# A change to a kernel

A Trainium2 kernel in Tile. Each change is traced through the code before it is run; then its result is given, and at the end why.

## The inputs

From the reference program:

~~~python
D_MODEL = 1024
BATCH = 1
SEQ = 1024
DEPTH = 2
NORM_EPS = 1e-6
GDN_HEADS = 4
GDN_HEAD_DIM = 128
GDN_WIDTH = GDN_HEADS * GDN_HEAD_DIM
GDN_CHUNK = 64
CONV_WIDTH = 4
GDN_COLS = 4 * GDN_WIDTH + 2 * GDN_HEADS
RWKV_HEADS = 8
RWKV_HEAD_DIM = 64
RWKV_WIDTH = RWKV_HEADS * RWKV_HEAD_DIM
DECAY_LORA = 64
AAA_LORA = 64
GATE_LORA = 128
RWKV_COLS = 3 * RWKV_WIDTH + DECAY_LORA + AAA_LORA + GATE_LORA
RWKV_GN_EPS = 64e-5
MIX_WIDTH = GDN_WIDTH + RWKV_WIDTH
LRU_WIDTH = D_MODEL
LRU_BLOCKS = 4
LRU_BLOCK = LRU_WIDTH // LRU_BLOCKS
LRU_C = 8.0
D_FF = -(-8 * D_MODEL // (3 * 256)) * 256
kernel_name = 'hybrid_gdn_rwkv7_rglru_block'
~~~

The reference program's inputs, by name, type and shape:

~~~text
x: float32 [1, 1024, 1024]
c: float32 [1, 1024]
norm_pre: float32 [2, 2, 1024]
norm_post: float32 [2, 2, 1024]
ada_w: float32 [2, 2, 1024, 3072]
ada_b: float32 [2, 2, 3072]
ffn_w_gate: float32 [2, 1024, 2816]
ffn_w_up: float32 [2, 1024, 2816]
ffn_w_down: float32 [2, 2816, 1024]
mix_w_in: float32 [1, 1024, 3848]
mix_w_out: float32 [1, 1024, 1024]
gdn_conv_w: float32 [1, 4, 1536]
gdn_a_log: float32 [1, 4]
gdn_dt_bias: float32 [1, 4]
gdn_norm_w: float32 [1, 128]
rwkv_mu: float32 [1, 1792]
rwkv_w0: float32 [1, 512]
rwkv_w2: float32 [1, 64, 512]
rwkv_a0: float32 [1, 512]
rwkv_a2: float32 [1, 64, 512]
rwkv_g2: float32 [1, 128, 512]
rwkv_k_k: float32 [1, 512]
rwkv_k_a: float32 [1, 512]
rwkv_r_k: float32 [1, 8, 64]
rwkv_ln_w: float32 [1, 512]
rwkv_ln_b: float32 [1, 512]
lru_w_in: float32 [1, 1024, 2048]
lru_conv_w: float32 [1, 4, 1024]
lru_conv_b: float32 [1, 1024]
lru_wa: float32 [1, 4, 256, 256]
lru_ba: float32 [1, 1024]
lru_wx: float32 [1, 4, 256, 256]
lru_bx: float32 [1, 1024]
lru_lambda: float32 [1, 1024]
lru_w_out: float32 [1, 1024, 1024]
~~~

## The kernel

This version passes the check below. Parts that the changes do not touch are left out, as marked.

~~~python
import math
from contextlib import ExitStack
from itertools import chain, cycle
import numpy as np
import concourse.bass as bass
import concourse.tile as tile
from concourse import mybir
from concourse._compat import with_exitstack
F32 = mybir.dt.float32
F32R = mybir.dt.float32r
F16 = mybir.dt.float16
BF16 = mybir.dt.bfloat16
AF = mybir.ActivationFunctionType
ALU = mybir.AluOpType
PSUM = bass.MemoryType.PSUM
DRAM = bass.MemoryType.DRAM
T, D, DFF = 1024, 1024, 2816
KD = D // 128
NF = DFF // 128
NORM_EPS = 1e-6
GN_EPS = 64e-5
EXPM05 = math.exp(-0.5)
PEK = (1, 3, 5, 7)
MIX0 = 12
FIRST_BG = 2
AHEAD = 6
COUNTS = ((33, 24, 13), (25, 28, 25))
F_BANKS = ("mm", "mm", "es", "sb", "sa", "sa", "sa", "sb")
M_BANKS = ("mm", "mm", "es", "sa", "mm", "mm", "es", "sa")
G_TAGS = ("p",) * 6 + ("s1",) * 4 + ("cy",) * 6 + ("ar",) * 2 + ("s2",) * 2 + ("e",) * 2
RSCALE = 1024.0
NC32 = 832
G_LEVELS = 7
R_LEVELS = 6
# ... lines 35 to 57 left out
class Block:
    def __init__(self, ctx, tc, a, out):
        self.ctx, self.tc, self.nc, self.a, self.out = ctx, tc, tc.nc, a, out
        self.n = 0
        self.run()
    def nm(self, s):
        self.n += 1
        return f"{s}_{self.n}"
    def pool(self, name, space=None):
        if space is None:
            return self.ctx.enter_context(self.tc.tile_pool(name=name, bufs=1))
        return self.ctx.enter_context(self.tc.tile_pool(name=name, bufs=1, space=space))
    def t(self, tag, shape, dt=F32, bufs=None):
        return self.pools[tag][0].tile(list(shape), dt, name=self.nm(tag), tag=tag, bufs=bufs or self.pools[tag][1])
    def tags(self, pool, **bufs):
        for k, b in bufs.items():
            self.pools[k] = (pool, b)
    def mm(self, out, lhsT, rhs, start=True, stop=True, more=False):
        self.nc.tensor.matmul(out, lhsT=lhsT, rhs=rhs, start=start, stop=stop, skip_group_check=more)
    def tr(self, out, in_, n=128):
        self.nc.tensor.transpose(out, in_, self.ident[:n, :n])
    def act(self, out, in_, func, bias=0.0, scale=1.0, accum_out=None):
        if accum_out is not None:
            return self.nc.scalar.activation(out, in_, func, bias=bias, scale=scale, accum_out=accum_out)
        return self.nc.scalar.activation(out, in_, func, bias=bias, scale=scale)
    def split(self, full, tag, eng=None):
        hi, lo = self.pair(tag)
        self.nc.vector.tensor_copy(hi, full)
        (eng or self.nc.vector).tensor_tensor(lo, full, hi, ALU.subtract)
        return hi, lo
    def rsqrt(self, ps, scale, eps_col, tag="e"):
        n = ps.shape[-1]
        s = self.t(tag, [128, n])
        self.act(s, ps, AF.Identity, bias=eps_col, scale=scale)
        y = self.t(tag, [128, n])
        self.act(y, s, AF.Abs_reciprocal_sqrt)
        q = self.t(tag, [128, n])
        self.act(q, y, AF.Square)
        self.nc.vector.scalar_tensor_tensor(s, s, -0.5, q, ALU.mult, ALU.mult)
        self.nc.vector.scalar_tensor_tensor(q, s, 1.5, y, ALU.add, ALU.mult)
        return q
    def load_w(self, w, c0, nk=KD, n=128, tag=None):
        nc = self.nc
        step = 512 // n
        out = []
        for k0 in range(0, nk, step):
            m = min(step, nk - k0)
            wf = self.t(next(self.wtags), [128, step, n])[:, :m]
            nc.sync.dma_start(wf, w[k0 * 128:(k0 + m) * 128, c0:c0 + n].rearrange("(k p) c -> p k c", p=128))
            wh = self.t(tag or "wh", [128, step, n], F32R)[:, :m]
            wl = self.t(tag or "wl", [128, step, n], F32R)[:, :m]
            nc.scalar.copy(wh, wf)
            (nc.gpsimd if self.pool_lo and (self.pool_lo > 1 or k0) else nc.vector).tensor_tensor(wl, wf, wh, ALU.subtract)
            out += [(wh[:, k], wl[:, k]) for k in range(m)]
        return out
    def now(self, steps):
        while True:
            try:
                next(steps)
            except StopIteration as e:
                return e.value
    def together(self, tasks):
# ... lines 120 to 130 left out
        return out
    def gemm_fm(self, ps, w, xs):
        self.now(self.gemm_steps(ps, w, xs))
    def gemm_steps(self, ps, w, xs):
        nk = len(xs)
        for k in range(nk):
            (wh, wl), (xh, xl) = w[k], xs[k]
            self.mm(ps, wh, xh, start=(k == 0), stop=False)
            self.mm(ps, wh, xl, start=False, stop=False)
            self.mm(ps, wl, xh, start=False, stop=(k == nk - 1))
            yield
    def run(self):
        nc, a = self.nc, self.a
        self.pools = {}
        self.bg = iter(())
        self.abufs = iter(())
        self.wtags = cycle(("wf",))
        self.pool_lo = False
        self.c = self.pool("const")
        main = self.pool("main")
        self.tags(main, wf=2, wh=3, wl=3, ht=16, yx=9, sm1=6, ss=8, e=8, jk=1)
        psum = self.pool("psum", PSUM)
        self.tags(psum, mm=2, es=1, sa=3, sb=2)
        x1, x2, x3, mT = [self.dram(n) for n in ("x1", "x2", "x3", "mT")]
        self.gd = self.dram("gd", 2 * NF * 2 * 128, 512)
        with ExitStack() as self.ctx:
            self.tags(self.pool("start"), a0=6, k0=12, k1=1, wab=1)
            E = mybir.EngineType
            with self.tc.manual_schedule(engines={E.DVE, E.PE}):
                hs, AB, others = self.start()
            others()
            self.setup_constants()
            self.mixer_params(a["mix_w_in"][0])
        with ExitStack() as self.ctx:
            self.tags(self.pool("work"), p=12, ar=2, s1=8, cy=12, s2=4, st=2, gb=2, ad=4)
            rest = self.ctx
            with ExitStack() as self.ctx:
# ... lines 168 to 171 left out
            self.layers(hs, AB, x1, x2, x3, late)
    def deepen(self):
        self.abufs = cycle((self.g2, self.w2a2, self.k16v))
        self.wtags = cycle(("wf",) * 2 + ("wd",) * 6)
    def pair(self, tag):
        if tag == "ar":
            u = self.t(tag, [128, 2, 512], F32R)
            return u[:, 0], u[:, 1]
        return self.t(tag, [128, 512], F32R), self.t(tag, [128, 512], F32R)
    def tick(self, n=1):
        for _ in range(n):
            next(self.bg, None)
    def drain(self):
        for _ in self.bg:
            pass
    def dram(self, name, n=T, m=D):
        return self.ctx.enter_context(self.tc.tile_pool(name="d" + name, bufs=1, space=DRAM)).tile([n, m], F32, name=name)
    def setup_constants(self):
        nc, a, c = self.nc, self.a, self.c
        k16 = c.tile([128, NC16], F16, name="k16")
        for j in range(0, NC16, 512):
            n = min(512, NC16 - j)
            st = self.t("k0", [128, 512])
            nc.sync.dma_start(st[:, :n], a["consts"][:, NC32 + j:NC32 + j + n])
# ... lines 196 to 203 left out
    def setup_columns(self):
# ... lines 205 to 208 left out
        k32 = c.tile([128, 448], F32, name="k32")
        nc.sync.dma_start(k32[:, 0:128], a["consts"][:, 0:128])
        nc.sync.dma_start(k32[:, 128:448], a["consts"][:, 512:NC32])
        kr = c.tile([128, 384], F32R, name="kr")
# ... lines 213 to 216 left out
        ks = c.tile([128, 192], F32, name="ks")
# ... lines 218 to 220 left out
        dv = c.tile([128, 48], F32, name="dv")
# ... lines 222 to 227 left out
        sc = c.tile([128, 8], F32, name="sc")
        self.act(sc, pcc[:, 0:8], AF.Silu)
        self.sc = sc
        s1 = self.t("k0", [128, 128])
# ... lines 232 to 234 left out
        s2 = self.t("k0", [128, 128])
# ... lines 236 to 247 left out
        s3 = self.t("k0", [128, 128])
# ... lines 249 to 254 left out
        cols = c.tile([128, 288], F32, name="cols")
# ... lines 256 to 259 left out
        for i, v in enumerate((4 * NORM_EPS, 512 * NORM_EPS ** 2, NORM_EPS, GN_EPS)):
            nc.vector.memset(dv[:, 32 + i:33 + i], v)
            self.eps[v] = dv[:, 32 + i:33 + i]
        def first():
            self.tr(pc[:, 0:128], s1)
            nc.vector.tensor_copy(cols[:, 0:128], pc[:, 0:128])
# ... lines 266 to 299 left out
    def softplus(self, x, n):
        nc = self.nc
        y = self.t("sm1", [128, n])
        self.act(y, x, AF.Abs)
        self.act(y, y, AF.Exp, scale=-1.0)
        l = self.softplus_rest(y, n)
        nc.vector.scalar_tensor_tensor(l, x, 0.0, l, ALU.max, ALU.add)
        return l
    def start(self):
        nc = self.nc
        first, others, small = self.setup_columns()
        ab = self.c.tile([128, 24], F32, name="ab00")
        A, B = ab[:, 16:24], ab[:, 0:8]
        xs, ss = [], []
        x = self.a["x"][0]
        def squares(t):
            xs.append(self.load_x(x, t))
            ss.append(self.t("sm1", [128, 2]))
            for j in range(2):
                self.square_sum(xs[t][j], ss[t][:, j:j + 1])
        def scaled(t):
            r = self.rstd(ss[t])
            for u in xs[t]:
                self.act(u, u, AF.Copy, scale=r)
# ... lines 324 to 328 left out
        accs, pts, sums, hs = {}, {}, {}, []
# ... lines 330 to 345 left out
        def total(cb):
            acc, row, _ = accs.pop(cb)
            sums[cb] = self.ada_total(acc, row)
        def put(cb):
            self.ada_put(ab, sums.pop(cb), cb, 0, 0)
        def turn(k):
            pts[k] = self.turned_x(xs, k, ("mm", "sb"))
        def finish(ks):
            for k in ks:
                full = self.modulated(pts.pop(k), A, B, k)
                hs.append(self.split(full, "ht", nc.gpsimd if k % 2 else None))
# ... lines 357 to 380 left out
    def ada_add(self, acc, st, k):
        if k == 0:
            self.nc.vector.tensor_scalar(acc, st, self.sc[:, 0:1], 0.0, ALU.mult, ALU.add)
        else:
            self.nc.vector.scalar_tensor_tensor(acc, st, self.sc[:, k:k + 1], acc, ALU.mult, ALU.add)
    def ada_total(self, acc, row=None):
        ps = self.t("es", [128, 512])
        for m in range(4):
            sl = slice(m * 128, (m + 1) * 128)
            self.mm(ps[:, m:m + 1], acc[:, sl], self.ones[:, 0:1], stop=row is None)
            if row is not None:
                self.mm(ps[:, m:m + 1], row[0:1, sl], self.ones[0:1, 0:1], start=False)
        return ps
    def ada_put(self, ab, ps, cb, l, s):
        nc = self.nc
        nb = self.adab(l, s)
        nc.vector.tensor_tensor(ab[:, cb * 4:cb * 4 + 4], ps[:, 0:4], nb[:, cb * 4:cb * 4 + 4], ALU.add)
        if cb in (2, 3):
            o = 4 * cb - 8
            nc.vector.scalar_tensor_tensor(ab[:, 16 + o:20 + o], ab[:, 8 + o:12 + o], 1.0, self.pre(l, s)[:, o:o + 4], ALU.add, ALU.mult)
    def ada_steps(self, l, s, tag, blocks, res, gtag):
        nc, a = self.nc, self.a
        w = a["ada_w"][l, s]
        if 0 in blocks:
            ab = self.c.tile([128, 24], F32, name=f"ab{l}{s}")
        res["G"] = []
        for cb in blocks:
            acc = self.t(tag, [128, 512])
            for k in range(KD):
                st = next(self.abufs, None)
                if st is None:
                    st = self.t(tag, [128, 512])
                nc.sync.dma_start(st, w[k * 128:(k + 1) * 128, cb * 512:(cb + 1) * 512])
                self.ada_add(acc, st, k)
                yield
            if cb < 4:
                self.ada_put(ab, self.ada_total(acc), cb, l, s)
                if cb == 3:
                    res["A"], res["B"] = ab[:, 16:24], ab[:, 0:8]
            else:
                ps = self.t("es", [128, 512])
                o = (cb - 4) * 512
                br = self.t(tag, [128, 512])
                nc.sync.dma_start(br[0:1], a["ada_b"][l, s:s + 1, 2048 + o:2560 + o])
                nc.vector.tensor_tensor(acc[0:1], acc[0:1], br[0:1], ALU.add)
                self.mm(ps, self.ones, acc)
                wp = self.t(tag, [128, 512])
                nc.sync.dma_start(wp, a["norm_post"][l, s, o:o + 512].partition_broadcast(128))
                g = self.t(gtag, [128, 512])
                nc.vector.tensor_tensor(g, ps, wp, ALU.mult)
                res["G"].append(g)
            yield
    def load_x(self, x, t, tag="yx"):
        out = []
        for j in range(2):
            u = self.t(tag, [128, 512])
            self.nc.sync.dma_start(u, x[t * 128:(t + 1) * 128, j * 512:(j + 1) * 512])
            out.append(u)
        return out
    def rstd(self, ss):
        nc = self.nc
        r = self.t("sm1", [128, 1])
        nc.vector.tensor_tensor(r, ss[:, 0:1], ss[:, 1:2], ALU.add)
        nc.vector.tensor_scalar(r, r, 1.0 / D, NORM_EPS, ALU.mult, ALU.add)
        nc.gpsimd.tensor_tensor(r, r, self.mhalf[:, 0:1], ALU.pow)
        return r
    def square_sum(self, x, col):
        self.act(self.t("jk", [128, 512], BF16), x, AF.Square, accum_out=col)
    def normed(self, x, h):
        nc = self.nc
        xs = []
        for t in range(4):
            u = self.load_x(x, 4 * h + t)
            ss = self.t("sm1", [128, 2])
            for j in range(2):
                self.square_sum(u[j], ss[:, j:j + 1])
            r = self.rstd(ss)
            for j in range(2):
                nc.vector.tensor_scalar(u[j], u[j], r, 0.0, ALU.mult, ALU.add)
            xs.append(u)
        return xs
    def turned_x(self, xs, k, banks=("mm",)):
        ps = self.t(banks[k % len(banks)], [128, 512])
        for t in range(4):
            self.tr(ps[:, t * 128:(t + 1) * 128], xs[t][k // 4][:, (k % 4) * 128:(k % 4) * 128 + 128])
        return ps
    def modulated(self, ps, A, B, k):
        full = self.t("e", [128, 512])
        self.act(full, ps, AF.Identity, bias=B[:, k:k + 1], scale=A[:, k:k + 1])
        return full
    def to_h(self, xs, A, B):
        return [self.split(self.modulated(self.turned_x(xs, k), A, B, k), "ht") for k in range(KD)]
    def prenorm(self, x, h, A, B):
        return self.to_h(self.normed(x, h), A, B)
    def down(self, lhs, w, h, x_in, x_out, Gb, banks, xtag="yx", last=False, aside=None):
        nc = self.nc
        nk = w.shape[0] // 128
        ss = [self.t("ss", [128, 2]) for _ in range(4)]
        ys = [[None, None] for _ in range(4)]
        xs = None
        def prod(ps, g, w, t, k):
            (gh, gl), (wh, wl) = g, w
            sl = slice(t * 128, (t + 1) * 128)
            self.mm(ps, gh[:, sl], wh, start=(k == 0), stop=False)
            self.mm(ps, gh[:, sl], wl, start=False, stop=False)
            self.mm(ps, gl[:, sl], wh, start=False, stop=(k == nk - 1))
        def scaled(t, half):
            self.square_sum(ps[t], ss[t][:, half:half + 1])
            y = self.t("yx", [128, 512])
            nc.vector.tensor_tensor(y, ps[t], Gb[half], ALU.mult)
            ys[t][half] = y
        def finish(t):
            r = self.rstd(ss[t])
            xt = xs[t] if xs else self.load_x(x_in, 4 * h + t)
            for j in range(2):
                nc.vector.scalar_tensor_tensor(xt[j], ys[t][j], r, xt[j], ALU.mult, ALU.add)
                nc.sync.dma_start(x_out[(4 * h + t) * 128:(4 * h + t + 1) * 128, j * 512:(j + 1) * 512], xt[j])
        for half in range(2):
            ps = [self.t(banks[4 * half + t], [128, 512]) for t in range(4)]
            tail = []
            for k in range(nk):
                g = lhs(k, half)
                self.tick()
                if aside and half == 0 and k == nk // 2:
                    aside()
                in_tail = last and half == 1 and k >= nk - 7
                wp, = self.load_w(w[k * 128:(k + 1) * 128], half * 512, 1, 512, "ht" if in_tail else None)
                if in_tail:
                    tail.append((k, g, wp))
                else:
                    for t in range(4):
                        prod(ps[t], g, wp, t, k)
                if half == 1 and xtag != "yx" and k == min(nk - 1, 8):
                    xs = [self.load_x(x_in, 4 * h + t, xtag) for t in range(4)]
            for t in range(4):
                for k, g, wp in tail:
                    prod(ps[t], g, wp, t, k)
                scaled(t, half)
                if tail:
                    finish(t)
        if not last:
            for t in range(4):
                finish(t)
    def ffn(self, l, hs, x_in, AB):
        nc, a = self.nc, self.a
        tt = nc.vector.tensor_tensor
        E = lambda: self.t("e", [128, 512])
        Y = lambda: self.t("yx", [128, 512])
        f32 = lambda x: x.bitcast(F32)
        flat = lambda x: x.rearrange("p k c -> p (k c)")
        b11, b21 = hs[:4], hs[4:]
        b22, t1, t2, t3, t4 = ([] for _ in range(5))
        raw, kept = {}, {}
        def parts(full, eng=None):
            wh = self.t("wh", [128, 4, 128], F32R)
            wl = self.t("wl", [128, 4, 128], F32R)
            nc.scalar.copy(flat(wh), full)
            (eng or nc.vector).tensor_tensor(flat(wl), full, flat(wh), ALU.subtract)
            return wh, wl
        def product(ps, w, xs, start):
            wh, wl = w
            for k in range(4):
                xh, xl = xs[k]
                self.mm(ps, wh[:, k], xh, start=start and k == 0, stop=False, more=not start)
                self.mm(ps, wh[:, k], xl, start=False, stop=False, more=not start)
                self.mm(ps, wl[:, k], xh, start=False, stop=k == 3, more=not start)
        def fetch(name, f):
            w = a[name][l]
            out = []
            for k0 in (0, 4):
                t = self.t(next(self.wtags), [128, 4, 128])
                nc.sync.dma_start(t, w[k0 * 128:(k0 + 4) * 128, 128 * f:128 * f + 128].rearrange("(k p) c -> p k c", p=128))
                out.append(flat(t))
            return out
        def first(f):
            raw[f] = a11, a12 = fetch("ffn_w_gate", f)
            pa = self.t("mm", [128, 512])
            product(pa, parts(a11, nc.gpsimd), b11, True)
            c1 = E()
            nc.scalar.copy(c1, pa)
            product(pa, parts(a12, nc.gpsimd), b21, False)
            s0 = E()
            self.act(s0, pa, AF.Silu)
            kept[f] = c1, s0
        def operands():
            xs = self.normed(x_in, 1)
            tags = iter(("p",) * 12 + ("s1",) * 8 + ("cy",) * 12 + ("s2",) * 4 + ("ar",) * 2)
            def split(full, n):
                hi, lo = self.pair(next(tags)) if n == "ar" else (self.t(next(tags), [128, 512], F32R) for _ in range(2))
                nc.scalar.copy(hi, full)
                return hi, lo
            for k in range(4):
                v12 = self.modulated(self.turned_x(xs, k), *AB, k)
                v22 = self.modulated(self.turned_x(xs, k + 4), *AB, k + 4)
                (h1, l1), (h2, l2) = b11[k], b21[k]
                d1 = E()
                tt(d1, v12, f32(h1), ALU.subtract)
                tt(d1, d1, f32(l1), ALU.subtract)
                tt(v12, v22, v12, ALU.subtract)
                d2 = E()
                tt(d2, v22, d1, ALU.subtract)
                for full, out in ((d1, t1), (d2, t2), (v12, t3), (v22, b22), (None, t4)):
                    if full is None:
                        tt(d2, f32(h2), d2, ALU.subtract)
                        tt(d2, d2, f32(l2), ALU.add)
                        full = d2
                    if out is t4 and k > 1:
                        hi, lo = self.pair("ar")
                    else:
                        hi, lo = self.t(next(tags), [128, 512], F32R), self.t(next(tags), [128, 512], F32R)
                    nc.scalar.copy(hi, full)
                    (nc.gpsimd if out in (t3, b22) else nc.vector).tensor_tensor(lo, full, hi, ALU.subtract)
                    out.append((hi, lo))
        def second(f):
            a11, a12 = raw[f]
            a21, a22 = fetch("ffn_w_up", f)
            s1, s2, s3, s4 = E(), E(), E(), E()
            nc.gpsimd.tensor_tensor(s1, a21, a22, ALU.add)
            tt(s2, s1, a11, ALU.subtract)
            nc.gpsimd.tensor_tensor(s3, a11, a21, ALU.subtract)
            tt(s4, a12, s2, ALU.subtract)
            c1, s0 = kept[f]
            pb = self.t("es", [128, 512])
            product(pb, parts(s2), t2, True)
            u2 = Y()
            tt(u2, pb, c1, ALU.add)
            pd = self.t("sb", [128, 512])
            product(pd, parts(s1), t1, True)
            pc = self.t("sa", [128, 512])
            product(pc, parts(s3), t3, True)
            u3 = Y()
            tt(u3, pc, u2, ALU.add)
            tt(u3, pd, u3, ALU.add)
            kept[f] = s0, s4, a22, u2, u3, pc, pd
        def third(f):
            s0, s4, a22, u2, u3, pc, pd = kept.pop(f)
            product(pd, parts(s4), b22, False)
            y = Y()
            tt(y, pd, u2, ALU.add)
            self.act(y, y, AF.Silu)
            tt(u3, u3, y, ALU.mult)
            product(pc, parts(a22, nc.gpsimd), t4, False)
            tt(u2, pc, u2, ALU.add)
            tt(u2, u2, s0, ALU.mult)
            for h, g in ((1, u3), (0, u2)):
                hi, lo = self.pair("yx")
                nc.scalar.copy(hi, g)
                tt(lo, g, hi, ALU.subtract)
                for n, x in enumerate((hi, lo)):
                    nc.sync.dma_start(self.gpart(h, f, n), f32(x))
        first(0)
        operands()
        first(1)
        for f in range(NF):
            second(f)
            if f + 2 < NF:
                first(f + 2)
            third(f)
            self.tick()
    def gpart(self, h, f, n):
        r = ((h * NF + f) * 2 + n) * 128
        return self.gd[r:r + 128]
    def load_g(self, h, f):
        hi, lo = self.pair(G_TAGS[f])
        for n, x in enumerate((hi, lo)):
            self.nc.sync.dma_start(x.bitcast(F32), self.gpart(h, f, n))
        return hi, lo
    def lru(self, h, hs):
        nc, a = self.nc, self.a
        tt, stt, ts = nc.vector.tensor_tensor, nc.vector.scalar_tensor_tensor, nc.vector.tensor_scalar
        w = a["lru_w_in"][0]
        col = self.col
        E = lambda: self.t("e", [128, 512])
        if h == 0:
# ... lines 655 to 657 left out
            self.cp = self.c.tile([128, 32], F32, name="cp")
# ... lines 659 to 662 left out
            self.carry = self.c.tile([128, 8], F32, name="carry")
        def branch(b):
            out = []
            for m in (2 * b, 2 * b + 1):
                ps = self.now(self.proj(w, 1024 + 128 * m, hs))
                cv = self.with_tail(ps, m, h)
                y = self.conv(ps, cv, lambda j: col["lru_conv_w"][:, 8 * j + m:8 * j + m + 1], col["lru_conv_b"][:, m:m + 1], "cy")
                out.append((y, self.split(y, "s1")))
            return out
        ys = []
# ... lines 673 to 714 left out
    def layers(self, hs, AB, x1, x2, x3, late):
        out = self.out[0]
        subs = [(0, x1, x2), (None, x2, x3), (1, x3, out)]
        ids = [(0, 1), (1, 0), (1, 1)]
        res = [dict() for _ in subs]
        for n, (l, x_in, x_out) in enumerate(subs):
            if n == 0:
                self.bg = chain(self.ada_steps(0, 1, "ad", (4, 5), res[0], "st"), self.ada_steps(1, 0, "ad", range(6), res[1], "gb"))
                late()
                self.deepen()
            else:
                self.bg = self.ada_steps(*ids[n + 1], "ad", range(6), res[n + 1], "st") if n + 1 < len(subs) else iter(())
            gs = {}
            if l is not None:
                self.ffn(l, hs, x_in, AB)
            for h in range(2):
                if l is None:
                    self.pool_lo = True
                    ys, w = self.lru(h, hs)
                    self.pool_lo = False
                    lhs = lambda k, half: ys[k]
                else:
                    w = self.a["ffn_w_down"][l]
                    for f in range(AHEAD if h == 0 else 0):
                        gs[0, f] = self.load_g(0, f)
                    def lhs(k, half):
                        if half == 0 and h == 0 and k + AHEAD < NF:
                            gs[0, k + AHEAD] = self.load_g(0, k + AHEAD)
                        g = gs[h, k]
                        if half == 1 and h == 0 and k >= 2:
                            gs[1, k - 2] = self.load_g(1, k - 2)
                        return g
# ... lines 747 to 749 left out
                nxt = []
                def aside():
                    if h == 0:
                        if l is None:
                            nxt.append(self.prenorm(x_in, 1, *AB))
                    elif n + 1 < len(subs):
                        self.drain()
                        nxt.append((res[n + 1]["A"], res[n + 1]["B"]))
                        nxt.append(self.prenorm(x_out, 0, *nxt[0]))
                self.down(lhs, w, h, x_in, x_out, res[n]["G"], F_BANKS[4:] + F_BANKS[:4],
                          "p" if l is None else "yx", n + 1 == len(subs) and h == 1, aside)
                if nxt:
                    hs = nxt[-1]
                    if h:
                        AB = nxt[0]
    def mixer(self, x, x_out, mT, hs, AB):
        nc, a, c = self.nc, self.a, self.c
        w = a["mix_w_in"][0]
        self.tails = c.tile([128, 26, 3], F32, name="tails")
        r0, r1 = {}, {}
        self.bg = chain(self.ada_steps(0, 0, "ad", (4, 5), r0, "gb"), self.ada_steps(0, 1, "ad", range(4), r1, None))
# ... lines 771 to 774 left out
        half = {}
        def inputs(n, hs):
# ... lines 777 to 787 left out
            return (yield from self.rwkv(w, hs, *half["lora"], i - 4, h))
        def second(n, steps):
            h, i = groups[n]
            o = yield from steps
            nc.sync.dma_start(mT[i * 128:(i + 1) * 128, h * 512:(h + 1) * 512], o)
        self.hs = hs
        bg, self.bg = self.bg, iter(())
        for n in range(len(groups) + 2):
            if n == FIRST_BG:
                self.bg = bg
            if n == len(groups):
                self.drain()
                AB = r1["A"], r1["B"]
# ... lines 801 to 825 left out
    def mix_out(self, h, x, x_out, mT, Gb, banks):
        nc = self.nc
        kept = {}
        def lhs(k, half):
            if k not in kept:
                u = self.t("e", [128, 512])
                nc.sync.dma_start(u, mT[k * 128:(k + 1) * 128, h * 512:(h + 1) * 512])
                if h == 0:
                    return self.split(u, "p")
                kept[k] = self.split(u, "p" if k < 6 else "s1")
            return kept[k]
        self.down(lhs, self.a["mix_w_out"][0], h, x, x_out, Gb, banks)
    def mixer_params(self, w):
        nc, a, c = self.nc, self.a, self.c
        g2 = c.tile([128, 512], F32, name="g2")
        nc.sync.dma_start(g2, a["rwkv_g2"][0])
        w2a2 = c.tile([128, 512], F32, name="w2a2")
        nc.sync.dma_start(w2a2[0:64], a["rwkv_w2"][0])
        nc.sync.dma_start(w2a2[64:128], a["rwkv_a2"][0])
        wab = self.t("wab", [128, KD, 8])
        nc.sync.dma_start(wab, w[:, 2048:2056].rearrange("(k p) c -> p k c", p=128))
        wabr = c.tile([128, 2, KD, 8], F32R, name="wabr")
        nc.vector.tensor_copy(wabr[:, 0], wab)
        nc.vector.tensor_tensor(wabr[:, 1], wab, wabr[:, 0], ALU.subtract)
        hd = c.tile([128, 16], F32, name="hd")
        nc.sync.dma_start(hd[:, 0:4], a["gdn_a_log"][0].partition_broadcast(128))
        nc.sync.dma_start(hd[:, 4:8], a["gdn_dt_bias"][0].partition_broadcast(128))
        self.act(hd[:, 8:12], hd[:, 0:4], AF.Exp)
        self.g2, self.w2a2, self.wabr, self.hd = g2, w2a2, wabr, hd
    def with_tail(self, ps, idx, h):
        nc = self.nc
        cv = self.t("e", [128, 515])
        if h == 0:
            nc.vector.memset(cv[:, 0:3], 0.0)
        else:
            nc.vector.tensor_copy(cv[:, 0:3], self.tails[:, idx, :])
        self.act(cv[:, 3:515], ps, AF.Copy)
        if h == 0:
            nc.vector.tensor_copy(self.tails[:, idx, :], cv[:, 512:515])
        return cv
    def proj(self, w, c0, hs):
        ps = self.t("mm", [128, 512])
        yield from self.gemm_steps(ps, self.load_w(w, c0), hs)
        self.tick()
        return ps
    def conv(self, ps, cv, wcol, bias=0.0, tag="e"):
        nc = self.nc
        y = self.t(tag, [128, 512])
        self.act(y, ps, AF.Identity, scale=wcol(3), bias=bias)
        for j in range(3):
            nc.vector.scalar_tensor_tensor(y, cv[:, j:j + 512], wcol(j), y, ALU.mult, ALU.add)
        return y
    def head_sum(self, x, mat, scale=1.0, tag="e", bank="es", more=None):
        q = self.t(tag, [128, 512])
        self.act(q, x, AF.Square, scale=scale)
        if more is not None:
            self.nc.vector.tensor_tensor(q, q, more, ALU.add)
        ps = self.t(bank, [128, 512])
        self.mm(ps, mat, q)
        return ps
    def gdn_scalars(self, hs, bank="mm"):
        nc = self.nc
        ps = self.t(bank, [128, 512])
# ... lines 889 to 919 left out
    def gdn(self, w, hs, sc, i, h):
        q = yield from self.gdn_inputs(w, hs, i, h)
        gp = self.gp
        def first():
            c = yield from self.gdn_first(q, sc, gp, i)
            return lambda: self.gdn_second(q, sc, c, i, h)
        return first
# ... lines 927 to 945 left out
        ps = (yield from self.proj(w, 1536 + 128 * i, hs))
        th = self.t("e", [128, 512])
        self.act(th, ps, AF.Tanh, scale=0.5)
        z = self.t("e", [128, 512])
        self.act(z, ps, AF.Identity, scale=self.hnw)
# ... lines 951 to 954 left out
    def inverse(self, lev, nlev, first, one16, one32, ones, prod, shape, turn):
        nc = self.nc
        pv = lambda ps: ps.rearrange("p (c n) -> p c n", n=shape[2])
        X = Z = None
        for n in range(nlev):
# ... lines 960 to 966 left out
            if n == 0:
                prod(pw, lv, None)
                yield
                X = self.t("h16", shape, F16)
                nc.vector.tensor_tensor(X, one16, pv(pw), ALU.subtract)
                Z = self.t("h16", shape, F16)
# ... lines 973 to 976 left out
            Y = self.t("h16", shape, F16)
# ... lines 978 to 983 left out
            X = self.t(("s1" if turn else "cy") if last else "h16", shape, F32 if last else F16)
# ... lines 985 to 988 left out
            Z = self.t("h16", shape, F16)
# ... lines 990 to 993 left out
        R = self.t("h16", shape, F16)
# ... lines 995 to 1005 left out
    def gdn_first(self, q, sc, gp, i):
# ... lines 1007 to 1031 left out
        def prod(ps, x, y):
            for t in range(4):
                self.mm(tl(ps, t), x[:, t], self.id16 if y is None else y[:, t])
        Z = yield from self.inverse(self.glev, G_LEVELS, e, bc(self.id16), bc(self.ident), bc(self.idents), prod, S4, False)
# ... lines 1036 to 1042 left out
        pb = bank()
# ... lines 1044 to 1070 left out
    def gdn_second(self, q, sc, carry, i, h):
# ... lines 1072 to 1077 left out
        if h == 0:
            S = self.t(f"S{i}", [128, 128])
            nc.vector.memset(S, 0.0)
            self.S[i] = S
        for t in range(4):
            S = self.S[i]
# ... lines 1084 to 1101 left out
        ss = self.head_sum(o, self.ones, 1.0, "s2", "sb", qq)
# ... lines 1103 to 1106 left out
    def shifted(self, ps, idx, j, h, tag):
        nc = self.nc
        cv = self.with_tail(ps, idx, h)
        y = self.t(tag, [128, 512])
        self.act(y, ps, AF.Identity, scale=self.omu[:, j:j + 1])
        nc.vector.scalar_tensor_tensor(y, cv[:, 2:514], self.col["rwkv_mu"][:, j:j + 1], y, ALU.mult, ALU.add)
        return y
    def rwkv_lora(self, w, hs, h):
        nc = self.nc
        wdad = self.shifted((yield from self.proj(w, 2056 + 1536, hs)), 24, 12, h, "st")
        self.act(wdad[0:64], wdad[0:64], AF.Tanh)
        sgd = self.shifted((yield from self.proj(w, 2056 + 1664, hs)), 25, 13, h, "st")
        self.act(sgd, sgd, AF.Tanh, scale=0.5)
        nc.vector.tensor_scalar(sgd, sgd, 0.5, 0.5, ALU.mult, ALU.add)
        return sgd, wdad
    def rwkv_inputs(self, w, hs, sgd, wdad, p, h):
        nc = self.nc
        tt, stt, ts = nc.vector.tensor_tensor, nc.vector.scalar_tensor_tensor, nc.vector.tensor_scalar
# ... lines 1125 to 1127 left out
        E = lambda: self.t("e", [128, 512])
# ... lines 1129 to 1137 left out
        G = E()
# ... lines 1139 to 1142 left out
        self.act(G, G, AF.Exp, scale=-1.0)
# ... lines 1144 to 1146 left out
        ss = self.head_sum(k, self.blk, cl(self.col["rwkv_k_k"]))
        rn = self.rsqrt(ss, 1.0, self.eps[NORM_EPS])
        stt(rn, k, cl(self.col["rwkv_k_k"]), rn, ALU.mult, ALU.mult)
        ar = self.t("ar", [128, 8, 2, 64])
# ... lines 1151 to 1163 left out
        pb = self.t("es", [128, 512])
# ... lines 1165 to 1169 left out
    def rwkv(self, w, hs, sgd, wdad, p, h):
        q = yield from self.rwkv_inputs(w, hs, sgd, wdad, p, h)
        def first():
            c = yield from self.rwkv_first(q)
            return lambda: self.rwkv_second(q, c, sgd, p, h)
        return first
    def rwkv_first(self, q):
        nc = self.nc
        ar, bt, kt, v, bo, egc = q
# ... lines 1179 to 1183 left out
        def each(ps, f, g, n=64):
            for c in range(8):
                for j in hh:
                    self.mm(ps[j, c * n:c * n + n], f(j, c), g(j, c))
# ... lines 1188 to 1200 left out
        def turned(x, tag):
            ps = bank()
            for i in range(4):
                self.tr(ps[:, i * 128:i * 128 + 128], x[:, i * 128:i * 128 + 128])
            yield
            y = self.t(tag, S8)
            yv, pv = y.rearrange("p (i e) n -> p i e n", e=2), ps.rearrange("p (i h n) -> p i h n", h=2, n=64)
            for e in (0, 1):
                for h in (0, 1):
                    nc.scalar.copy(yv[hh[h], :, e], pv[hh[e], :, h])
            return y
        ab, abq = yield from masked(bt, ("s1", "cy"))
        def prod(ps, x, y):
            each(ps, lambda j, c: x[j, c], (lambda j, c: self.i64h[j]) if y is None else (lambda j, c: y[j, c]))
        Z = yield from self.inverse(self.rlev, R_LEVELS, ab, bc(self.i64h), bc(self.i64), bc(self.i64s), prod, S8, True)
# ... lines 1216 to 1223 left out
        py = bank()
# ... lines 1225 to 1235 left out
    def rwkv_second(self, q, carry, sgd, p, h):
        nc = self.nc
        ar, bt, kt, v, bo, egc = q
# ... lines 1239 to 1243 left out
        if h == 0:
            S = self.t(f"S{key}", [128, 64])
            nc.vector.memset(S, 0.0)
            self.S[key] = S
        for c in range(8):
            S = self.S[key]
# ... lines 1250 to 1277 left out
        ss = self.head_sum(yT, self.blk, 1.0, "s2", "sb")
# ... lines 1279 to 1287 left out
INS = ["x", "c", "norm_pre", "norm_post", "ada_w", "ada_b", "ffn_w_gate", "ffn_w_up", "ffn_w_down",
# ... lines 1289 to 1293 left out
def block_kernel(ctx, tc, ins, out):
    Block(ctx, tc, ins, out)
def kernel(**inputs):
# ... lines 1297 to 1300 left out
    for name in INS + ["consts"]:
        arr = np.ascontiguousarray(make_constants() if name == "consts" else inputs[name])
        arrays[f"in_{name}_dram"] = arr
        aps[name] = nc.dram_tensor(f"in_{name}_dram", arr.shape, mybir.dt.from_np(arr.dtype), kind="ExternalInput").ap()
    out = nc.dram_tensor("out_0_dram", (1, T, D), F32, kind="ExternalOutput").ap()
# ... lines 1306 to 1310 left out
~~~

## The check

Each version is built for the chip and then run in the instruction-level simulator with its race detector on. The run must end, and the outputs must be finite and agree with the reference within bounds. A version can fail by a data race, a semaphore race, a deadlock, NaN or inf, wrong values, a read of memory that it has not written, or a refusal by the build. The simulator fills memory that was never written with NaN and refuses most reads of bytes that still belong to an earlier tile. Tile gives a tile its slot at its first write; tiles of one tag take their slots in the order in which the code first writes them, while other ready work may be reordered; a deadlock over slots is found when the kernel is built. The race detector takes semaphore waits and drains, with what follows from them, as order. Queue order serves between TensorE's matmuls and transposes, except in the row-tile case below; on another engine it does not order a compute instruction's write after an earlier compute instruction's read, whatever the distance. It also counts as data races, when nothing orders them, two engines on one PSUM bank and 32-partition quadrant, reads included; two matmuls from different row tiles of one tiling mode into one bank and quadrant; and two Pool instructions in which different Q7 cores both read or both write the same 16 partitions, the cores being counted from each operand's start partition. A wait on an engine's compute instruction covers its earlier compute instructions. Most reads of SBUF or PSUM bytes last written under another tensor's name are refused, padding included.

## Change 1, to the kernel above

~~~diff
--- before.py
+++ after.py
@@ -23,7 +23,7 @@
 PEK = (1, 3, 5, 7)
 MIX0 = 12
 FIRST_BG = 2
-AHEAD = 6
+AHEAD, PRE, MID = 6, 6, 4
 COUNTS = ((33, 24, 13), (25, 28, 25))
 F_BANKS = ("mm", "mm", "es", "sb", "sa", "sa", "sa", "sb")
 M_BANKS = ("mm", "mm", "es", "sa", "mm", "mm", "es", "sa")
@@ -153,6 +153,7 @@
         self.tags(psum, mm=2, es=1, sa=3, sb=2)
         x1, x2, x3, mT = [self.dram(n) for n in ("x1", "x2", "x3", "mT")]
         self.gd = self.dram("gd", 2 * NF * 2 * 128, 512)
+        self.cd = self.dram("cd", 2 * (PRE + MID) * 128, 512)
         with ExitStack() as self.ctx:
             self.tags(self.pool("start"), a0=6, k0=12, k1=1, wab=1)
             E = mybir.EngineType
@@ -464,20 +465,20 @@
         for t in range(4):
             self.tr(ps[:, t * 128:(t + 1) * 128], xs[t][k // 4][:, (k % 4) * 128:(k % 4) * 128 + 128])
         return ps
-    def modulated(self, ps, A, B, k):
-        full = self.t("e", [128, 512])
+    def modulated(self, ps, A, B, k, tag="e"):
+        full = self.t(tag, [128, 512])
         self.act(full, ps, AF.Identity, bias=B[:, k:k + 1], scale=A[:, k:k + 1])
         return full
     def to_h(self, xs, A, B):
         return [self.split(self.modulated(self.turned_x(xs, k), A, B, k), "ht") for k in range(KD)]
     def prenorm(self, x, h, A, B):
         return self.to_h(self.normed(x, h), A, B)
-    def down(self, lhs, w, h, x_in, x_out, Gb, banks, xtag="yx", last=False, aside=None):
+    def down(self, lhs, w, h, x_in, x_out, Gb, banks, xtag="yx", tail=(None, 0), keep=False, aside=None):
         nc = self.nc
         nk = w.shape[0] // 128
         ss = [self.t("ss", [128, 2]) for _ in range(4)]
         ys = [[None, None] for _ in range(4)]
-        xs = None
+        ttag, ntail = tail
         def prod(ps, g, w, t, k):
             (gh, gl), (wh, wl) = g, w
             sl = slice(t * 128, (t + 1) * 128)
@@ -491,37 +492,43 @@
             ys[t][half] = y
         def finish(t):
             r = self.rstd(ss[t])
-            xt = xs[t] if xs else self.load_x(x_in, 4 * h + t)
+            xt = self.load_x(x_in, 4 * h + t, xtag)
             for j in range(2):
                 nc.vector.scalar_tensor_tensor(xt[j], ys[t][j], r, xt[j], ALU.mult, ALU.add)
                 nc.sync.dma_start(x_out[(4 * h + t) * 128:(4 * h + t + 1) * 128, j * 512:(j + 1) * 512], xt[j])
+            if keep:
+                s2 = self.t("ss", [128, 2])
+                for j in range(2):
+                    self.square_sum(xt[j], s2[:, j:j + 1])
+                r = self.rstd(s2)
+                for j in range(2):
+                    nc.vector.tensor_scalar(ys[t][j], xt[j], r, 0.0, ALU.mult, ALU.add)
         for half in range(2):
             ps = [self.t(banks[4 * half + t], [128, 512]) for t in range(4)]
-            tail = []
+            held = []
             for k in range(nk):
                 g = lhs(k, half)
                 self.tick()
                 if aside and half == 0 and k == nk // 2:
                     aside()
-                in_tail = last and half == 1 and k >= nk - 7
-                wp, = self.load_w(w[k * 128:(k + 1) * 128], half * 512, 1, 512, "ht" if in_tail else None)
-                if in_tail:
-                    tail.append((k, g, wp))
+                late = half == 1 and k >= nk - ntail
+                wp, = self.load_w(w[k * 128:(k + 1) * 128], half * 512, 1, 512, ttag if late else None)
+                if late:
+                    held.append((k, g, wp))
                 else:
                     for t in range(4):
                         prod(ps[t], g, wp, t, k)
-                if half == 1 and xtag != "yx" and k == min(nk - 1, 8):
-                    xs = [self.load_x(x_in, 4 * h + t, xtag) for t in range(4)]
             for t in range(4):
-                for k, g, wp in tail:
+                for k, g, wp in held:
                     prod(ps[t], g, wp, t, k)
                 scaled(t, half)
-                if tail:
+                if held:
                     finish(t)
-        if not last:
+        if not ntail:
             for t in range(4):
                 finish(t)
-    def ffn(self, l, hs, x_in, AB):
+        return ys
+    def ffn(self, l, hs):
         nc, a = self.nc, self.a
         tt = nc.vector.tensor_tensor
         E = lambda: self.t("e", [128, 512])
@@ -530,7 +537,7 @@
         flat = lambda x: x.rearrange("p k c -> p (k c)")
         b11, b21 = hs[:4], hs[4:]
         b22, t1, t2, t3, t4 = ([] for _ in range(5))
-        raw, kept = {}, {}
+        kept = {}
         def parts(full, eng=None):
             wh = self.t("wh", [128, 4, 128], F32R)
             wl = self.t("wl", [128, 4, 128], F32R)
@@ -552,8 +559,8 @@
                 nc.sync.dma_start(t, w[k0 * 128:(k0 + 4) * 128, 128 * f:128 * f + 128].rearrange("(k p) c -> p k c", p=128))
                 out.append(flat(t))
             return out
-        def first(f):
-            raw[f] = a11, a12 = fetch("ffn_w_gate", f)
+        def first(f, away=False):
+            a11, a12 = fetch("ffn_w_gate", f)
             pa = self.t("mm", [128, 512])
             product(pa, parts(a11, nc.gpsimd), b11, True)
             c1 = E()
@@ -561,25 +568,25 @@
             product(pa, parts(a12, nc.gpsimd), b21, False)
             s0 = E()
             self.act(s0, pa, AF.Silu)
-            kept[f] = c1, s0
-        def operands():
-            xs = self.normed(x_in, 1)
-            tags = iter(("p",) * 12 + ("s1",) * 8 + ("cy",) * 12 + ("s2",) * 4 + ("ar",) * 2)
-            def split(full, n):
-                hi, lo = self.pair(next(tags)) if n == "ar" else (self.t(next(tags), [128, 512], F32R) for _ in range(2))
-                nc.scalar.copy(hi, full)
-                return hi, lo
+            kept[f] = [(lambda x=x: x) for x in (c1, s0)]
+            if away:
+                for n, x in enumerate((c1, s0)):
+                    nc.sync.dma_start(self.cpart(f, n), x)
+                    kept[f][n] = lambda n=n: self.back(f, n)
+        def operands(xs):
+            tags = iter(("p",) * 12 + ("s1",) * 8 + ("cy",) * 12 + ("s2",) * 4)
+            A = lambda: self.t("ad", [128, 512])
             for k in range(4):
-                v12 = self.modulated(self.turned_x(xs, k), *AB, k)
-                v22 = self.modulated(self.turned_x(xs, k + 4), *AB, k + 4)
+                v12 = self.modulated(self.turned_x(xs, k), *self.AB, k, "ad")
+                v22 = self.modulated(self.turned_x(xs, k + 4), *self.AB, k + 4, "ad")
                 (h1, l1), (h2, l2) = b11[k], b21[k]
-                d1 = E()
+                d1 = A()
                 tt(d1, v12, f32(h1), ALU.subtract)
                 tt(d1, d1, f32(l1), ALU.subtract)
+                d2 = A()
+                tt(d2, v22, d1, ALU.subtract)
                 tt(v12, v22, v12, ALU.subtract)
-                d2 = E()
-                tt(d2, v22, d1, ALU.subtract)
-                for full, out in ((d1, t1), (d2, t2), (v12, t3), (v22, b22), (None, t4)):
+                for full, out in ((d2, t2), (d1, t1), (v12, t3), (v22, b22), (None, t4)):
                     if full is None:
                         tt(d2, f32(h2), d2, ALU.subtract)
                         tt(d2, d2, f32(l2), ALU.add)
@@ -592,9 +599,9 @@
                     (nc.gpsimd if out in (t3, b22) else nc.vector).tensor_tensor(lo, full, hi, ALU.subtract)
                     out.append((hi, lo))
         def second(f):
-            a11, a12 = raw[f]
+            a11, a12 = fetch("ffn_w_gate", f)
             a21, a22 = fetch("ffn_w_up", f)
-            s1, s2, s3, s4 = E(), E(), E(), E()
+            s1, s2, s3, s4 = Y(), Y(), Y(), Y()
             nc.gpsimd.tensor_tensor(s1, a21, a22, ALU.add)
             tt(s2, s1, a11, ALU.subtract)
             nc.gpsimd.tensor_tensor(s3, a11, a21, ALU.subtract)
@@ -603,7 +610,7 @@
             pb = self.t("es", [128, 512])
             product(pb, parts(s2), t2, True)
             u2 = Y()
-            tt(u2, pb, c1, ALU.add)
+            tt(u2, pb, c1(), ALU.add)
             pd = self.t("sb", [128, 512])
             product(pd, parts(s1), t1, True)
             pc = self.t("sa", [128, 512])
@@ -621,22 +628,28 @@
             tt(u3, u3, y, ALU.mult)
             product(pc, parts(a22, nc.gpsimd), t4, False)
             tt(u2, pc, u2, ALU.add)
-            tt(u2, u2, s0, ALU.mult)
+            tt(u2, u2, s0(), ALU.mult)
             for h, g in ((1, u3), (0, u2)):
-                hi, lo = self.pair("yx")
+                hi = self.t("yx", [128, 512], F32R)
                 nc.scalar.copy(hi, g)
-                tt(lo, g, hi, ALU.subtract)
-                for n, x in enumerate((hi, lo)):
-                    nc.sync.dma_start(self.gpart(h, f, n), f32(x))
-        first(0)
-        operands()
-        first(1)
-        for f in range(NF):
-            second(f)
-            if f + 2 < NF:
-                first(f + 2)
-            third(f)
-            self.tick()
+                tt(g, g, f32(hi), ALU.subtract)
+                nc.sync.dma_start(self.gpart(h, f, 0), f32(hi))
+                nc.sync.dma_start(self.gpart(h, f, 1), g)
+        def rest(ahead):
+            for f in range(NF):
+                second(f)
+                if ahead <= f + 1 < NF:
+                    first(f + 1)
+                third(f)
+                self.tick()
+        return first, operands, rest
+    def cpart(self, f, n):
+        r = (2 * f + n) * 128
+        return self.cd[r:r + 128]
+    def back(self, f, n):
+        x = self.t("e", [128, 512])
+        self.nc.sync.dma_start(x, self.cpart(f, n))
+        return x
     def gpart(self, h, f, n):
         r = ((h * NF + f) * 2 + n) * 128
         return self.gd[r:r + 128]
@@ -720,14 +733,24 @@
         for n, (l, x_in, x_out) in enumerate(subs):
             if n == 0:
                 self.bg = chain(self.ada_steps(0, 1, "ad", (4, 5), res[0], "st"), self.ada_steps(1, 0, "ad", range(6), res[1], "gb"))
-                late()
-                self.deepen()
             else:
                 self.bg = self.ada_steps(*ids[n + 1], "ad", range(6), res[n + 1], "st") if n + 1 < len(subs) else iter(())
+            self.AB = AB
             gs = {}
             if l is not None:
-                self.ffn(l, hs, x_in, AB)
+                first, operands, rest = self.ffn(l, hs)
+                if n == 0:
+                    for f in range(PRE):
+                        first(f, True)
+                    xs = late()
+                    self.deepen()
+                ahead = (PRE if n == 0 else 0) + MID
+                for f in range(ahead - MID, ahead):
+                    first(f, True)
+                operands(xs)
+                rest(ahead)
             for h in range(2):
+                keep = h == 1 and l is None
                 if l is None:
                     self.pool_lo = True
                     ys, w = self.lru(h, hs)
@@ -756,8 +779,9 @@
                         self.drain()
                         nxt.append((res[n + 1]["A"], res[n + 1]["B"]))
                         nxt.append(self.prenorm(x_out, 0, *nxt[0]))
-                self.down(lhs, w, h, x_in, x_out, res[n]["G"], F_BANKS[4:] + F_BANKS[:4],
-                          "p" if l is None else "yx", n + 1 == len(subs) and h == 1, aside)
+                last = n + 1 == len(subs) and h == 1
+                xs = self.down(lhs, w, h, x_in, x_out, res[n]["G"], F_BANKS[4:] + F_BANKS[:4],
+                               "s2" if keep else "yx", ("cy", 6) if keep else ("ht", 7) if last else (None, 0), keep, aside)
                 if nxt:
                     hs = nxt[-1]
                     if h:
@@ -834,7 +858,10 @@
                     return self.split(u, "p")
                 kept[k] = self.split(u, "p" if k < 6 else "s1")
             return kept[k]
-        self.down(lhs, self.a["mix_w_out"][0], h, x, x_out, Gb, banks)
+        if h == 0:
+            self.down(lhs, self.a["mix_w_out"][0], h, x, x_out, Gb, banks)
+        else:
+            return self.down(lhs, self.a["mix_w_out"][0], h, x, x_out, Gb, banks, "s2", ("cy", 6), True)
     def mixer_params(self, w):
         nc, a, c = self.nc, self.a, self.c
         g2 = c.tile([128, 512], F32, name="g2")
~~~

### Trace

1. The hunks in diff order.
 - Constants: `AHEAD, PRE, MID = 6, 6, 4`.
 - `run`: new DRAM tile `cd`, 2 x 10 x 128 = 2560 rows by 512.
 - `modulated`: a tag argument.
 - `down`: `tail=(tag, n)`, `keep`, residual loads now only in `finish` with `xtag`, a second rstd into `ys`, and `ys` returned.
 - `ffn`: `first` may send c1 and s0 to `cd`; `operands(xs)` takes its four temporaries from tag "ad" instead of "e", with d2 split before d1; `second` fetches the gate again and puts s1..s4 in "yx"; g's low part is made in place; `rest`, `cpart` and `back` are new.
 - `layers`: six `first` calls before `late()`, four after, then `operands(xs)` and `rest(ahead)`.
 - `mix_out`: for h=1 it passes "s2", ("cy", 6), True and returns the list.

2. `cd` indices. `cpart` uses r = (2f+n)*128. f=0,n=0 gives 0; f=5,n=1 gives 11*128; f=9,n=1 gives 19*128 = 2432, ending at 2560. That is in bounds. Each part is written by `first(f, True)` before `back` reads it, on the same named tile, so Tile sees the dependency. In the l=1 sub-layer ahead=4 and only f=0..3 are rewritten and read.

3. Loop in `rest`. With ahead=10: f=0 to 8 issue no `first`; f=9 gives f+1=10 and `first(10)`; f=20 gives `first(21)`; f=21 gives none. With ahead=4, f=3 starts `first(4)`. All of 0..21 have a `kept` entry. `c1()` and `s0()` work for both lambda kinds, since x and n are bound as defaults and f is the argument of `first`.

4. Does the tail of `down` with "cy" fit? nk=8 and ntail=6, so k=2..7 in half 1 are held. Each `load_w` with n=512 has step=1 and takes one wh and one wl: 12 "cy" tiles for bufs 12, of 512 fp32 each. In the mixer the lhs pairs are `kept` in p (k<6, 12 tiles) and s1 (4 tiles), not cy. It fits exactly. For the LRU call the tags of `ys` lie in lines left out, so that side is not decided.

5. Does `keep` overrun "yx" (9)? Four half-0 y tiles stay, and half 1 adds one per t, reaching 8. Residuals come from "s2" (4, two per t). The normalised x overwrites `ys[t][j]` in place after the residual add has read it. Eight yx tiles stay live to `operands`, and the `first` calls between use only wf/wd, wh, wl, mm and e. "ss" holds four plus one s2 at a time, within 8. No overrun.

6. `second` with Y. At its start s1..s4 take four yx tiles, then u2, u3, and y in `third`: 7 in all, plus hi for g, while s1, s2 and s3 are dead by then. Nine suffice. `tt(g, g, f32(hi), ALU.subtract)` writes g after `scalar.copy(hi, g)` has read it; Tile tracks that WAR across engines.

7. Tag "ad", bufs=4 in the "work" pool. Who else uses it? `ada_steps(..., "ad", ...)` takes `acc`, `st` (when `abufs` is empty), `br` and `wp`. In `layers` with n=0, `self.bg = chain(self.ada_steps(0, 1, "ad", (4, 5), ...), ...)` is set before `late()`. The question is whether an `acc` is live when `operands` starts.

8. Ticks counted. `first` does not tick. `late` has its body among the mixer's missing lines, but the value handed to `operands` has to be the list returned by `mix_out(1, ...)`, so `late` runs that `down`. There nk=8, two halves, one `self.tick()` per k: 16 steps. Steps 1..8 do cb=4, k=0..7; step 9 does its G block and yields; steps 10..16 do cb=5, k=0..6. So after `late()` the cb=5 `acc` has seven of eight additions. The next tick is in `rest`, after `third(0)`. `acc` is therefore allocated from "ad" and still needed all through `operands`.

9. Slots in `operands`, k=0: `v12` (ad), `v22` (ad), `d1 = A()`, then `d2 = A()`, first written by `tt(d2, v22, d1, ALU.subtract)`. With `acc` that makes five tiles for four slots. At d2's first write, which of the others can be gone?
 - v12 is still read by `tt(v12, v22, v12, ...)` and by the t3 split.
 - v22 is read by that line, by d2 itself and by the b22 split.
 - d1 is read by d2 itself and by the t1 split.

10. Can reordering free one? The `tags` iterator gives "p" for its first 12 names. At k=0 the five splits take ten p tiles, in the order t2 (from d2), t1, t3, b22, t4. Tiles of one tag are first written in code order, so the p tiles for t1, t3 and b22 cannot be written before those for t2, and those need d2. So v12, v22 and d1 cannot be released before d2 exists.

11. Can `acc` be released early by pulling the background step forward? The last `ada_add` takes `st` from `abufs` after `deepen`, so it could run. But cb=5 then does `br = self.t(tag, ...)` in "ad", and `acc[0:1] + br[0:1]` and `self.mm(ps, self.ones, acc)` follow. `br` is a later "ad" tile than d2, so its first write comes after d2's. `acc` waits for `br`, `br` waits for d2, and d2 waits for a slot held by acc, v12, v22 or d1. The cycle is closed.

12. Would the earlier code have met this? Its `operands` drew v12, v22, d1 and d2 from "e" (8 slots), so the live `acc` did no harm. The tag change is what brings the fifth tile. In the l=1 sub-layer `bg` is `iter(())` and the former one was drained in `aside`, so there four fit in four.

13. What rests on unseen lines: that `late` does not drain `bg` itself, and that no hidden line gives "ad" more slots. The `deepen` call after `late`, which gives `abufs` to the remaining background work, agrees with `bg` being unfinished there. Extra hidden ticks would help only if the count landed exactly on a block end (18, 27 and so on).

14. Weighing. The other places close or are undecided. The slot cycle over "ad" at the first trip of `operands` in sub-layer 0 does not depend on timing, since tag order fixes it, and it is met when the kernel is built. The forecast is a deadlock over slots.

Verdict before the run: it deadlocks (chance of passing: 7 in 100).

### Result

The version deadlocked.

~~~text
DeadlockException: Deadlock detected!
Tile wf_3171_13983 (needed by I-13984, InstDMACopy from kernel.py::559) is waiting for a slot of tag 'wf' of pool 'main' (bufs=2); all of that tag's slots are held by wf_3111_13724, wf_3112_13726.
Tile yx_3116_13733 (needed by I-13737, InstTensorTensor from kernel.py::606) is waiting for a slot of tag 'yx' of pool 'main' (bufs=9); all of that tag's slots are held by yx_2930_13085, yx_2932_13089, yx_2934_13093, yx_2936_13097, yx_2978_13226, yx_2987_13271, yx_2996_13316, yx_3005_13361, yx_3115_13732.
Tile wd_3173_13987 (needed by I-13988, InstDMACopy from kernel.py::559) is waiting for a slot of tag 'wd' of pool 'deep' (bufs=6); all of that tag's slots are held by wd_3113_13728, wd_3114_13730, wd_3139_13850, wd_3140_13852, wd_3141_13854, wd_3142_13856.
Tile mm_3081_13642 (needed by I-13643, InstMatmult from kernel.py::78) is waiting for a slot of tag 'mm' of pool 'psum' (bufs=2); all of that tag's slots are held by mm_3065_13600, mm_3067_13607.
Tile ad_3054_13575 (needed by I-13576, InstTensorTensor from kernel.py::587) is waiting for a slot of tag 'ad' of pool 'work' (bufs=4); all of that tag's slots are held by ad_2948_13130, ad_3050_13563, ad_3052_13570, ad_3053_13572.
Tile e_3240_14271 (needed by I-14272, InstDMACopy from kernel.py::651) is waiting for a slot of tag 'e' of pool 'main' (bufs=8); all of that tag's slots are held by e_3123_13758, e_3136_13835, e_3151_13884, e_3164_13961, e_3183_14017, e_3196_14094, e_3212_14145, e_3225_14222.
If the tiles on a line above must be live at the same time, raise bufs= for their tag or give some of them another tag.
  line 1333, in kernel: with tile.TileContext(nc) as tc:
~~~

## Trying a fix

Steps 7 to 11 found this. The line for `ad_3054` at I-13576 is d2's first write: `ad_3050`, `ad_3052` and `ad_3053` are v12, v22 and d1, and `ad_2948` is the cb=5 `acc` of step 8, left unfinished. A repair must finish that block first; its own generator, exhausted after `deepen`, does so without new slots.

~~~diff
--- before.py
+++ after.py
@@ -733,5 +733,6 @@
         for n, (l, x_in, x_out) in enumerate(subs):
             if n == 0:
-                self.bg = chain(self.ada_steps(0, 1, "ad", (4, 5), res[0], "st"), self.ada_steps(1, 0, "ad", range(6), res[1], "gb"))
+                gate = self.ada_steps(0, 1, "ad", (4, 5), res[0], "st")
+                self.bg = chain(gate, self.ada_steps(1, 0, "ad", range(6), res[1], "gb"))
             else:
                 self.bg = self.ada_steps(*ids[n + 1], "ad", range(6), res[n + 1], "st") if n + 1 < len(subs) else iter(())
@@ -745,4 +746,6 @@
                     xs = late()
                     self.deepen()
+                    for _ in gate:
+                        pass
                 ahead = (PRE if n == 0 else 0) + MID
                 for f in range(ahead - MID, ahead):
~~~

The loop runs the last `ada_add` and the cb=5 gain block, so `acc`, `br` and `wp` leave "ad" before v12, and the four temporaries fit in four slots. The next generator starts only at a tick in `rest`. The waits on yx, wf, wd, mm and e should follow from the same cycle. The main risk is hidden: the LRU `down` now holds twelve "cy" tiles and loads residuals into "s2", while the tags of its `ys` are in left-out lines. Chance of passing: 80 in 100.

The patched version passed the check.

The pass confirms that finishing block 5's reduction before `operands` cures the slot cycle, and that the LRU call's "cy" tail and "s2" residuals, the try's stated doubt, also hold; the patched version was not run on a chip. What is given up is the freedom to leave those last two background steps to ticks in `rest`. The try says that a repair must finish that block first; that is too strict, since raising `ad` above 4, if SBUF has room, or taking one of the four temporaries from a tag with a free slot would also break the cycle. No run tested either.

## Why change 1 failed

The deciding rule is Tile's: tiles of one tag are first written in code order. A tile whose release needs a later tile of the same tag therefore holds its slot against every tile of that tag first written between them. Before change 1 the temporaries of `operands` came from "e", with 8 slots, so the suspended block's accumulator in "ad" did not compete with them.

On a chip. The build stops while the instructions are being ordered, so no program exists and nothing reaches a chip.

The trace in hindsight. Steps 8 to 11 decided it, and they hold.

Step 8 rested on the left-out body of `late`, and step 13 named that doubt. The failure settles that `late` did not drain the block and that "ad" has 4 slots. Step 4's doubt about the LRU call's "cy" tiles is not settled by the failure; the patched version keeps the same tail there and passes. The runs showed no second fault.

To carry over. When a change adds tiles to a tag that a suspended background generator also uses, or shifts where the generator is suspended, count the generator's steps up to that point and add the tiles it still holds. Check too whether releasing them needs a later tile of the same tag.
